# Loading, splitting and multiplying the second weight unit of the first projection in two halves

A Trainium2 kernel in raw Bass, reviewed for correctness before it was run.

## The reference

~~~python
import math
import jax, jax.numpy as jnp
from jax import lax
import numpy as np
D_MODEL = 1024
BATCH = 1
SEQ = 256
DEPTH = 2
CHUNK = 64
Q_BLOCK = 128
HEAD_DIM = 64
A_HEADS = 8
A_KV_HEADS = 2
A_WINDOW = 128
A_WINDOW_CHUNKS = A_WINDOW // CHUNK
B_HEADS = 8
FORGET_BIAS_INIT = 2.0
C_HEADS = D_MODEL // (2 * HEAD_DIM)
A_Q = A_HEADS * HEAD_DIM
A_KV = A_KV_HEADS * HEAD_DIM
B_W = B_HEADS * HEAD_DIM
EVEN_IN = A_Q + 2 * A_KV + 3 * B_W + B_HEADS
EVEN_MIX = A_Q + B_W
C_QK = 2 * C_HEADS * HEAD_DIM
C_V = C_HEADS * 2 * HEAD_DIM
ODD_IN = 2 * C_QK + C_V
D_FF = 2816
N_EXPERTS = 8
TOP_K = 2
D_FF_EXPERT = 3584
MOE_BLOCK = 256
N_EVEN = (DEPTH + 1) // 2
N_ODD = DEPTH // 2
ALPHA = (2.0 * DEPTH) ** 0.25
BETA = (8.0 * DEPTH) ** -0.25
LN_EPS = 1e-5
RMS_EPS = 1e-5
NEG_INF = -1e30
kernel_name = "hybrid_swa_fox_diffattn_moe_deepnorm"
def layer_norm(x, g, b):
    xf = x.astype(jnp.float32)
    mu = jnp.mean(xf, axis=-1, keepdims=True)
    var = jnp.mean(jnp.square(xf - mu), axis=-1, keepdims=True)
    return ((xf - mu) * lax.rsqrt(var + LN_EPS) * g + b).astype(x.dtype)
def alibi_slopes(n):
    return jnp.asarray(2.0 ** (-8.0 * np.arange(1, n + 1) / n), dtype=jnp.float32)
def swiglu(x, w_gate, w_up, w_down):
    return jnp.dot(jax.nn.silu(jnp.dot(x, w_gate)) * jnp.dot(x, w_up), w_down)
def sliding_window_sink_attention(q, k, v, sinks, slopes):
    bsz, seq, n_heads, dh = q.shape
    n_kv = k.shape[2]
    grp = n_heads // n_kv
    n_chunks = seq // CHUNK
    lead = (A_WINDOW_CHUNKS - 1) * CHUNK
    band = A_WINDOW_CHUNKS * CHUNK
    qc = q.reshape(bsz, n_chunks, CHUNK, n_kv, grp, dh)
    pad = ((0, 0), (lead, 0), (0, 0), (0, 0))
    kc = jnp.pad(k, pad).reshape(bsz, n_chunks + A_WINDOW_CHUNKS - 1, CHUNK, n_kv, dh)
    vc = jnp.pad(v, pad).reshape(bsz, n_chunks + A_WINDOW_CHUNKS - 1, CHUNK, n_kv, dh)
    kb = jnp.concatenate([kc[:, j:j + n_chunks] for j in range(A_WINDOW_CHUNKS)], axis=2)
    vb = jnp.concatenate([vc[:, j:j + n_chunks] for j in range(A_WINDOW_CHUNKS)], axis=2)
    s = jnp.einsum('bcikgd,bcjkd->bckgij', qc, kb).astype(jnp.float32) * (dh ** -0.5)
    qi = jnp.arange(CHUNK)[:, None]
    kj = jnp.arange(band)[None, :]
    dist = jnp.abs(qi - kj + lead).astype(jnp.float32)
    s = s - slopes.reshape(n_kv, grp, 1, 1) * dist
    key_pos = jnp.arange(n_chunks)[:, None] * CHUNK + jnp.arange(band)[None, :] - lead
    valid = (key_pos >= 0)[None, :, None, None, None, :]
    s = jnp.where(valid, s, NEG_INF)
    sink = sinks.astype(jnp.float32).reshape(1, 1, n_kv, grp, 1, 1)
    m = jnp.maximum(jnp.max(s, axis=-1, keepdims=True), sink)
    p = jnp.exp(s - m)
    probs = p / (jnp.sum(p, axis=-1, keepdims=True) + jnp.exp(sink - m))
    o = jnp.einsum('bckgij,bcjkd->bcikgd', probs.astype(v.dtype), vb)
    return o.reshape(bsz, seq, n_heads * dh)
def forgetting_attention(q, k, v, log_f):
    bsz, seq, n_heads, dh = q.shape
    cum = jnp.cumsum(log_f.astype(jnp.float32), axis=1).transpose(0, 2, 1)
    outs = []
    for blk in range(seq // Q_BLOCK):
        lo, hi = blk * Q_BLOCK, (blk + 1) * Q_BLOCK
        s = jnp.einsum('bihd,bjhd->bhij', q[:, lo:hi], k[:, :hi]).astype(jnp.float32) * (dh ** -0.5)
        s = s + cum[:, :, lo:hi, None] - cum[:, :, None, :hi]
        causal = jnp.arange(lo, hi)[:, None] >= jnp.arange(hi)[None, :]
        s = jnp.where(causal, s, NEG_INF)
        p = jax.nn.softmax(s, axis=-1)
        outs.append(jnp.einsum('bhij,bjhd->bihd', p.astype(v.dtype), v[:, :hi]))
    return jnp.concatenate(outs, axis=1).reshape(bsz, seq, n_heads * dh)
def differential_attention(q, k, v, lam, slopes):
    bsz, seq, _, n_heads, dh = q.shape
    outs = []
    for blk in range(seq // Q_BLOCK):
        lo, hi = blk * Q_BLOCK, (blk + 1) * Q_BLOCK
        s = jnp.einsum('biphd,bjphd->bphij', q[:, lo:hi], k[:, :hi]).astype(jnp.float32) * (dh ** -0.5)
        tpos = jnp.arange(lo, hi)[:, None]
        spos = jnp.arange(hi)[None, :]
        dist = jnp.abs(tpos - spos).astype(jnp.float32)
        s = s - slopes[:, None, None] * dist
        mask = (spos // CHUNK) <= (tpos // CHUNK)
        s = jnp.where(mask, s, NEG_INF)
        p = jax.nn.softmax(s, axis=-1)
        a = p[:, 0] - lam * p[:, 1]
        outs.append(jnp.einsum('bhij,bjhd->bihd', a.astype(v.dtype), v[:, :hi]))
    return jnp.concatenate(outs, axis=1)
def even_mixer(x, w_in, b_forget, sinks, w_out):
    bsz, seq, _ = x.shape
    h = jnp.dot(x, w_in)
    cuts = [A_Q, A_Q + A_KV, A_Q + 2 * A_KV, A_Q + 2 * A_KV + B_W,
            A_Q + 2 * A_KV + 2 * B_W, A_Q + 2 * A_KV + 3 * B_W]
    qa, ka, va, qb, kb, vb, fb = jnp.split(h, cuts, axis=-1)
    qa = qa.reshape(bsz, seq, A_HEADS, HEAD_DIM)
    ka = ka.reshape(bsz, seq, A_KV_HEADS, HEAD_DIM)
    va = va.reshape(bsz, seq, A_KV_HEADS, HEAD_DIM)
    qb = qb.reshape(bsz, seq, B_HEADS, HEAD_DIM)
    kb = kb.reshape(bsz, seq, B_HEADS, HEAD_DIM)
    vb = vb.reshape(bsz, seq, B_HEADS, HEAD_DIM)
    log_f = jax.nn.log_sigmoid((fb + b_forget).astype(jnp.float32))
    oa = sliding_window_sink_attention(qa, ka, va, sinks, alibi_slopes(A_HEADS))
    ob = forgetting_attention(qb, kb, vb, log_f)
    return jnp.dot(jnp.concatenate([oa, ob], axis=-1), w_out)
def odd_mixer(x, w_in, lq1, lk1, lq2, lk2, subln_g, w_out, lambda_init):
    bsz, seq, _ = x.shape
    h = jnp.dot(x, w_in)
    q, k, v = jnp.split(h, [C_QK, 2 * C_QK], axis=-1)
    q = q.reshape(bsz, seq, 2, C_HEADS, HEAD_DIM)
    k = k.reshape(bsz, seq, 2, C_HEADS, HEAD_DIM)
    v = v.reshape(bsz, seq, C_HEADS, 2 * HEAD_DIM)
    lam = (jnp.exp(jnp.sum(lq1.astype(jnp.float32) * lk1.astype(jnp.float32)))
           - jnp.exp(jnp.sum(lq2.astype(jnp.float32) * lk2.astype(jnp.float32))) + lambda_init)
    o = differential_attention(q, k, v, lam, alibi_slopes(C_HEADS)).astype(jnp.float32)
    o = o * lax.rsqrt(jnp.mean(jnp.square(o), axis=-1, keepdims=True) + RMS_EPS)
    o = (o * subln_g * (1.0 - lambda_init)).astype(x.dtype)
    return jnp.dot(o.reshape(bsz, seq, C_HEADS * 2 * HEAD_DIM), w_out)
def moe_swiglu(x, w_router, w_gate, w_up, w_down):
    bsz, seq, d = x.shape
    xt = x.reshape(-1, d)
    n_tok = xt.shape[0]
    n_assign = n_tok * TOP_K
    logits = jnp.dot(xt, w_router).astype(jnp.float32)
    top_logit, top_e = lax.top_k(logits, TOP_K)
    gate = jax.nn.softmax(top_logit, axis=-1)
    flat_e = top_e.reshape(-1).astype(jnp.int32)
    flat_tok = jnp.arange(n_assign, dtype=jnp.int32) // TOP_K
    order = jnp.argsort(flat_e)
    sorted_e = flat_e[order]
    sorted_tok = flat_tok[order]
    sorted_gate = gate.reshape(-1)[order]
    counts = jnp.bincount(flat_e, length=N_EXPERTS).astype(jnp.int32)
    padded_counts = ((counts + MOE_BLOCK - 1) // MOE_BLOCK) * MOE_BLOCK
    padded_end = jnp.cumsum(padded_counts)
    padded_start = padded_end - padded_counts
    start = jnp.cumsum(counts) - counts
    rank = jnp.arange(n_assign, dtype=jnp.int32) - start[sorted_e]
    dest = padded_start[sorted_e] + rank
    n_rows = n_assign + N_EXPERTS * MOE_BLOCK
    n_blocks = n_rows // MOE_BLOCK
    row_tok = jnp.zeros((n_rows,), jnp.int32).at[dest].set(sorted_tok)
    row_w = jnp.zeros((n_rows,), jnp.float32).at[dest].set(sorted_gate)
    block_e = jnp.minimum(
        jnp.searchsorted(padded_end, jnp.arange(n_blocks, dtype=jnp.int32) * MOE_BLOCK, side='right'),
        N_EXPERTS - 1).astype(jnp.int32)
    x_rows = xt[row_tok].reshape(n_blocks, MOE_BLOCK, d)
    def expert_block(args):
        xb, e = args
        return swiglu(xb, w_gate[e], w_up[e], w_down[e])
    y_rows = lax.map(expert_block, (x_rows, block_e)).reshape(n_rows, d)
    y_rows = y_rows * row_w[:, None].astype(y_rows.dtype)
    out = jax.ops.segment_sum(y_rows, row_tok, num_segments=n_tok)
    return out.reshape(bsz, seq, d)
def setup_inputs(seed: int = 0) -> dict:
    key = jax.random.key(seed)
    ks = iter(jax.random.split(key, 32))
    def nrm(shape, scale):
        return scale * jax.random.normal(next(ks), shape, jnp.float32)
    D = D_MODEL
    return {
        "x": nrm((BATCH, SEQ, D), 1.0),
        "e_w_in": nrm((N_EVEN, D, EVEN_IN), D ** -0.5),
        "e_b_forget": FORGET_BIAS_INIT + nrm((N_EVEN, B_HEADS), 0.1),
        "e_sinks": nrm((N_EVEN, A_HEADS), 0.5),
        "e_w_out": nrm((N_EVEN, EVEN_MIX, D), BETA * EVEN_MIX ** -0.5),
        "e_ln1_g": 1.0 + nrm((N_EVEN, D), 0.02),
        "e_ln1_b": nrm((N_EVEN, D), 0.02),
        "e_w_gate": nrm((N_EVEN, D, D_FF), D ** -0.5),
        "e_w_up": nrm((N_EVEN, D, D_FF), D ** -0.5),
        "e_w_down": nrm((N_EVEN, D_FF, D), BETA * D_FF ** -0.5),
        "e_ln2_g": 1.0 + nrm((N_EVEN, D), 0.02),
        "e_ln2_b": nrm((N_EVEN, D), 0.02),
        "o_w_in": nrm((N_ODD, D, ODD_IN), D ** -0.5),
        "o_lambda_q1": nrm((N_ODD, HEAD_DIM), 0.1),
        "o_lambda_k1": nrm((N_ODD, HEAD_DIM), 0.1),
        "o_lambda_q2": nrm((N_ODD, HEAD_DIM), 0.1),
        "o_lambda_k2": nrm((N_ODD, HEAD_DIM), 0.1),
        "o_subln_g": 1.0 + nrm((N_ODD, 2 * HEAD_DIM), 0.02),
        "o_w_out": nrm((N_ODD, C_V, D), BETA * C_V ** -0.5),
        "o_ln1_g": 1.0 + nrm((N_ODD, D), 0.02),
        "o_ln1_b": nrm((N_ODD, D), 0.02),
        "o_w_router": nrm((N_ODD, D, N_EXPERTS), D ** -0.5),
        "o_w_gate": nrm((N_ODD, N_EXPERTS, D, D_FF_EXPERT), D ** -0.5),
        "o_w_up": nrm((N_ODD, N_EXPERTS, D, D_FF_EXPERT), D ** -0.5),
        "o_w_down": nrm((N_ODD, N_EXPERTS, D_FF_EXPERT, D), BETA * D_FF_EXPERT ** -0.5),
        "o_ln2_g": 1.0 + nrm((N_ODD, D), 0.02),
        "o_ln2_b": nrm((N_ODD, D), 0.02),
    }
def reference(x, e_w_in, e_b_forget, e_sinks, e_w_out, e_ln1_g, e_ln1_b,
              e_w_gate, e_w_up, e_w_down, e_ln2_g, e_ln2_b,
              o_w_in, o_lambda_q1, o_lambda_k1, o_lambda_q2, o_lambda_k2, o_subln_g,
              o_w_out, o_ln1_g, o_ln1_b, o_w_router, o_w_gate, o_w_up, o_w_down,
              o_ln2_g, o_ln2_b):
    for layer in range(DEPTH):
        if layer % 2 == 0:
            i = layer // 2
            mix = even_mixer(x, e_w_in[i], e_b_forget[i], e_sinks[i], e_w_out[i])
            x = layer_norm(ALPHA * x + mix, e_ln1_g[i], e_ln1_b[i])
            ffn = swiglu(x, e_w_gate[i], e_w_up[i], e_w_down[i])
            x = layer_norm(ALPHA * x + ffn, e_ln2_g[i], e_ln2_b[i])
        else:
            i = layer // 2
            lambda_init = 0.8 - 0.6 * math.exp(-0.3 * layer)
            mix = odd_mixer(x, o_w_in[i], o_lambda_q1[i], o_lambda_k1[i], o_lambda_q2[i],
                            o_lambda_k2[i], o_subln_g[i], o_w_out[i], lambda_init)
            x = layer_norm(ALPHA * x + mix, o_ln1_g[i], o_ln1_b[i])
            ffn = moe_swiglu(x, o_w_router[i], o_w_gate[i], o_w_up[i], o_w_down[i])
            x = layer_norm(ALPHA * x + ffn, o_ln2_g[i], o_ln2_b[i])
    return x
_drawn_inputs = setup_inputs
def setup_inputs(seed=0):
    import zlib
    import numpy as np
    out = dict(_drawn_inputs(seed))
    spreads = {}
    factors = {'e_b_forget': 64.0,
     'e_sinks': 8.0,
     'o_lambda_q1': 3.264,
     'o_lambda_k1': 5.007,
     'o_lambda_q2': 3.233,
     'o_lambda_k2': 4.407,
     'o_subln_g': 7.521,
     'o_ln2_g': 7.793,
     'o_ln2_b': 7.844}
    for name, (base, spread) in spreads.items():
        noise = np.random.default_rng([zlib.crc32(name.encode()), seed]).standard_normal(out[name].shape)
        drawn = base * np.exp(spread * noise) if base else spread * noise
        out[name] = __import__('jax').numpy.asarray(drawn.astype(out[name].dtype))
    for name, factor in factors.items():
        out[name] = (out[name] * factor).astype(out[name].dtype)
    return out
~~~

## The kernel before

This version passed the check below.

Parts that the change does not touch are left out, as marked.

~~~python
from contextlib import ExitStack
import numpy as np
import concourse.bass as bass
from concourse import mybir
ALU = mybir.AluOpType
ACT = mybir.ActivationFunctionType
AX_X = mybir.AxisListType.X
F32 = mybir.dt.float32
F32R = mybir.dt.float32r
I32 = mybir.dt.int32
P = 128
D = 1024
TOK = 256
TB = TOK // P
KT = D // P
CHUNK = 64
DH = 64
HEADS = 8
A_Q, A_KV, B_W = 512, 128, 512
D_FF = 2816
N_EXP = 8
D_FFE = 3584
ALPHA = 4.0 ** 0.25
EPS = 1e-5
LAMBDA_INIT = 0.8 - 0.6 * float(np.exp(-0.3))
BIG = 3.0e38
UNIT = 2048
FC = D_FF // 256
EC = D_FFE // 512
U_IN_E, U_OUT, U_FFN, U_IN_O = 10, 4, 3 * FC, 12
K_OUT_E = U_IN_E
K_FFN = K_OUT_E + U_OUT
K_IN_O = K_FFN + U_FFN
K_OUT_O = K_IN_O + U_IN_O
N_DENSE = K_OUT_O + U_OUT
PER_EXP = 6 * EC
SPLIT_AHEAD = 3
N_MOE = N_EXP * PER_EXP
N_PASS1 = N_MOE + SPLIT_AHEAD
DENSE_SLOTS = 7
SLOTS = 14
assert N_DENSE % DENSE_SLOTS == 0 and PER_EXP % SLOTS == 0
assert N_DENSE % SPLIT_AHEAD == 0 and PER_EXP % SPLIT_AHEAD == 0
FFN_ORDER = []
# ... lines 45 to 47 left out
EXP_ORDER = []
# ... lines 49 to 53 left out
C_ID, C_TRI, C_QS, C_IOTA, C_REV, C_TOK, C_END = 0, 128, 384, 388, 516, 524, 526
BIAS_W = 384
B_A, B_B, B_C, B_END = 0, 384, 768, 1152
GROUPS = [("A", 0, 0), ("A", 1, 0), ("B", 0, 0), ("B", 1, 0),
          ("C", 0, 0), ("C", 0, 1), ("C", 1, 0), ("C", 1, 1)]
TR_BEFORE = [0]
for _kind, _qblk, _map in GROUPS:
    TR_BEFORE.append(TR_BEFORE[-1] + (2 * (_qblk + 1) if _kind != "C" or _map == 1 else 0))
WARM_START, WARM_FIRST, WARM_NORM, WARM_HEADS = 9, 7, 12, 2
WARM_ROUTE = (8, 8, 4, 3, 8)
# ... lines 64 to 78 left out
LAST_SLOT = moe_slot(N_MOE - SLOTS)[0]
TAIL_BANKS = (7, 4, 0, 2)
PICK_AT = (26, 29, 32, 35)
ROWS_AT = (0, 2, 4, 6, 8, 10, 12)
def trunk(nc, x_in, w_dense, w_moe, cst, bias_cst, vec_rows, sinks, b_forget, lam_rows, subln, w_router, out):
    with ExitStack() as ctx:
        def sb(name, shape, dt=F32):
            return ctx.enter_context(nc.sbuf_tensor(name, shape, dt))
        def sem(name):
            return ctx.enter_context(nc.semaphore(name))
# ... lines 89 to 121 left out
        cum_rows = nc.dram_tensor("cum_rows", (8, TOK), F32, kind="Internal").ap()
        pick_row = mx[:, 0, 0:2 * TB].bitcast(I32)
        pick_gate = rec[:, 0, 0:2 * TB]
        y_rows = nc.dram_tensor("y_rows", (N_EXP * P, D), F32, kind="Internal").ap()
        x_rows = nc.dram_tensor("x_rows", (TOK, D), F32, kind="Internal").ap()
# ... lines 127 to 136 left out
        S = [extra[:, 6144 + 2048 * i:8192 + 2048 * i].rearrange("p (h n) -> p h n", h=8) for i in range(2)]
# ... lines 138 to 140 left out
        PT = 2 * PT2 + [None, PT2[0], None, PT2[1]]
# ... lines 142 to 152 left out
        picked = [spare[:, D * i:D * i + D] for i in range(3)] + [y]
        xo = raw[:, (LAST_SLOT + 1) * UNIT:(LAST_SLOT + 2) * UNIT].rearrange("p (t n) -> p t n", t=TB)
        bias = work[:, 0:B_END]
        wr_raw = extra[:, 5712:5776].rearrange("p (k n) -> p k n", n=8)
        sub_g = work[:, B_END:B_END + 128]
        lam_in = extra[:, 5520:5712].rearrange("p (i n) -> p i n", n=DH)
        lam_in2 = biasb[:, 0, 0:DH]
        ohot = work[:, 1024:1280].rearrange("p (t s) -> p t s", t=TB)
        def out_half(t, nn):
            return t[:, 4 - 4 * nn:8 - 4 * nn, P:TOK]
        def expert_hidden(c, f):
            if c < EC - 1:
                return hth[:, f * P:(f + 1) * P], htl[:, f * P:(f + 1) * P]
            return xth[:, f, P:TOK], xtl[:, f, P:TOK]
        def expert_hidden_all(c):
            if c < EC - 1:
                return [t[:, :].rearrange("p (k n) -> p k n", k=4) for t in (hth, htl)]
            return [t[:, 0:4, P:TOK] for t in (xth, xtl)]
        def out_bank(nn):
            return ps[5 + nn][:, :].rearrange("p (k n) -> p k n", k=4)
        rt = [spare[:, 16 * i:16 * i + 16].rearrange("p (t n) -> p t n", t=TB) for i in range(16)]
        r1 = [spare[:, 256 + 2 * i:258 + 2 * i] for i in range(9)]
        ident = con[:, C_ID:C_ID + 128]
        tri = con[:, C_TRI:C_TRI + 128]
        ones = con[:, C_TRI + 128:C_TRI + 256]
        iota = con[:, C_IOTA:C_IOTA + 128]
        revidx = con[:, C_REV:C_REV + 8]
        ps = [ctx.enter_context(nc.psum_tensor(f"ps{i}", [P, 512], F32)) for i in range(8)]
        loaded = [sem(f"loaded{i}") for i in range(SLOTS)]
        first_in = sem("first_half_unit_in")
        first_hi = sem("first_half_unit_hi_ready")
        first_lo = sem("first_half_unit_lo_ready")
        c_in = sem("consts_in")
        x_here = [sem(f"x_block{tb}_in") for tb in range(TB)]
        small_in = sem("small_rows_in")
        tables_in = sem("bias_and_router_in")
        gb_in = sem("gain_bias_in")
        hi_rdy = sem("hi_ready")
        lo_rdy = sem("lo_ready")
        w_used = sem("w_used")
        src_rdy = sem("src_ready")
        x_half = sem("x_first_half_ready")
        y_left = sem("branch_sum_left_halves_ready")
        xt_ps = sem("xt_in_psum")
        xth_rdy = sem("xth_ready")
        xtl_rdy = sem("xtl_ready")
        in_ev = sem("proj_evacuated")
        s_ps = sem("scores_in_psum")
        s_max = sem("scores_biased")
        neg_rdy = sem("negmax_ready")
        e_rdy = sem("exp_ready")
        snk_exp = sem("sink_exp_ready")
        tr_ps = sem("probs_t_in_psum")
        pt_ev = sem("probs_t_ready")
        o_ps = sem("attn_out_in_psum")
        o_ev = sem("attn_out_ready")
# ... lines 209 to 273 left out
        OUT_BANKS = [(0,), (1,), (2,), (3,), None, (0, 1), None, (2, 3)]
# ... lines 275 to 280 left out
        BETWEEN = [{4: [("scores", 0, 4)], 5: [("turn", 0, 0), ("scores", 1, 0)],
# ... lines 282 to 284 left out
                    9: [("turn", 5, 0), ("scores", 6, 0)], 10: [("scores", 7, 0)],
                    11: [("values", 5, 12), ("turn", 7, 0)]}]
        def heads_in_psum(qblk):
            return [ps[OUT_BANKS[5 + 2 * qblk][h // 4]][:, (h % 4) * P:(h % 4) * P + P] for h in range(8)]
        VALUE_ORDER = (0, 1, 2, 3, 5, 7)
        SCORE_ORDER = (0, 2, 1, 3, 4, 6, 5, 7)
        def score_at(h):
            return ps[2 * (h % 2) + h // 4], (h // 2 % 2) * 256
        def unit(t, j):
            return t[:, j % SPLIT_AHEAD, :]
        def as_cols(t, j):
            return unit(t, j).rearrange("p (k n) -> p k n", k=KT)
        def as_rows(t, j):
            return unit(t, j).rearrange("p (k n) -> p k n", k=2)
        def as_half(t, j):
            return unit(t, j).rearrange("p (k n) -> p k n", k=4)
        def yb(tb, n):
            return ps[4 + 2 * tb + n]
        block = ctx.enter_context(nc.Block())
        @block.sync
        def _(sp):
            def load(src, s):
                sp.dma_start(raw[:, s * UNIT:(s + 1) * UNIT], src).then_inc(loaded[s], 16)
            sp.dma_start(x[:, 0, :], x_in[0, 0:P, :]).then_inc(x_here[0], 16)
            sp.dma_start(raw[:, 0:UNIT // 2], w_dense[0][:, 0:UNIT // 2]).then_inc(first_in, 16)
            sp.dma_start(x[:, 1, :], x_in[0, P:2 * P, :]).then_inc(x_here[1], 16)
            sp.dma_start(raw[:, UNIT // 2:UNIT], w_dense[0][:, UNIT // 2:UNIT]).then_inc(loaded[0], 16)
            for k in range(1, N_DENSE):
                if k >= DENSE_SLOTS:
                    sp.wait_ge(lo_rdy, k - DENSE_SLOTS + 1)
                load(w_dense[k], dense_slot(k)[0])
            for m in range(SLOTS):
                if m < DENSE_SLOTS - 1:
                    sp.wait_ge(o_ps, 6)
                elif m == DENSE_SLOTS - 1:
                    for tb in range(TB):
                        sp.wait_ge(src_rdy, 7 + tb)
                        sp.dma_start(x_rows[tb * P:(tb + 1) * P, :], x[:, tb, :]).then_inc(xr_out, 16)
                else:
                    sp.wait_ge(lo_rdy, N_DENSE + m - 2 * DENSE_SLOTS + 1)
                load(w_moe[m], moe_slot(m)[0])
            with sp.Fori(0, N_EXP - 1) as e:
                for j in range(PER_EXP):
                    if j == 4:
                        sp.wait_ge(ye_rdy, e * 2 + 1)
                        sp.dma_start(y_rows[bass.ds(e * P, P), :], y).then_inc(y_out, 16)
                    sp.wait_ge(lo_rdy, e * PER_EXP + (N_DENSE + j + 1))
                    load(w_moe[e * PER_EXP + (SLOTS + j)], moe_slot(SLOTS + j)[0])
            for m in range(SLOTS + (N_EXP - 1) * PER_EXP, N_MOE):
                if m == SLOTS + (N_EXP - 1) * PER_EXP + 4:
                    sp.wait_ge(ye_rdy, (N_EXP - 1) * 2 + 1)
                    sp.dma_start(y_rows[(N_EXP - 1) * P:N_EXP * P, :], y).then_inc(y_out, 16)
                sp.wait_ge(lo_rdy, N_DENSE + m - SLOTS + 1)
                load(w_moe[m], moe_slot(m)[0])
            def store(n):
                for tb in range(TB):
                    for c, done, before in ((slice(0, 512), x_half, 6), (slice(512, D), src_rdy, 8)):
                        sp.wait_ge(done, before + 2 * n + tb + 1)
                        sp.dma_start(out[0, tb * P:(tb + 1) * P, c], xo[:, tb, c]).then_inc(stored, 16)
            sp.wait_ge(flag_rdy, 1)
            more = sp.value_load(flag[0:1, 0:1], min_val=0, max_val=1)
            store(0)
            with sp.If(more > 0):
                sp.wait_ge(stored, 64)
                for m in range(SLOTS):
                    load(w_moe[m], moe_slot(m)[0])
                with sp.Fori(N_EXP, 2 * N_EXP - 1) as e:
                    for j in range(PER_EXP):
                        sp.wait_ge(lo_rdy, e * PER_EXP + (N_DENSE + j + 1))
                        load(w_moe[(e - N_EXP) * PER_EXP + (SLOTS + j)], moe_slot(SLOTS + j)[0])
                for m in range(SLOTS + (N_EXP - 1) * PER_EXP, N_PASS1):
                    sp.wait_ge(lo_rdy, N_DENSE + N_MOE + m - SLOTS + 1)
                    load(w_moe[m], moe_slot(m)[0])
                store(1)
                sp.wait_ge(stored, 128)
            with sp.Else():
                sp.wait_ge(stored, 64)
        @block.gpsimd
        def _(pool):
# ... lines 364 to 367 left out
            pool.dma_start(sub_g, subln.partition_broadcast(P)).then_inc(small_in, 16)
            pool.wait_ge(loaded[1], 16)
            pool.dma_start(bias, bias_cst).then_inc(tables_in, 16)
            pool.dma_start(wr_raw, w_router).then_inc(tables_in, 16)
# ... lines 372 to 378 left out
            def gather_rows(n):
                pool.wait_ge(ix_rdy, n)
                pool.wait_ge(ga_ps, n)
                pool.indirect_dma_start(out=xg, out_offset=None, in_=x_rows[:, :],
                                        in_offset=bass.IndirectOffsetOnAxis(ap=slot_tok[:, 0:1], axis=0),
                                        bounds_check=TOK - 1, oob_is_err=False).then_inc(ga_in, 16)
            pool.wait_ge(s_max, 8 * len(GROUPS))
            pool.memset(y, 0.0).then_inc(ye_rdy, 1)
# ... lines 387 to 392 left out
            for i in range(2 * TB):
                pool.indirect_dma_start(out=picked[i], out_offset=None, in_=y_rows[:, :],
                                        in_offset=bass.IndirectOffsetOnAxis(ap=pick_row[:, i:i + 1], axis=0),
                                        bounds_check=N_EXP * P - 1, oob_is_err=False).then_inc(pick_in, 16)
            pool.wait_ge(lo_rdy, N_DENSE + N_MOE - SLOTS + 1)
            pool.dma_start(gb_last, vec_rows[3].partition_broadcast(P)).then_inc(gb_in, 16)
            pool.wait_ge(flag_rdy, 1)
            more = pool.value_load(flag[0:1, 0:1], min_val=0, max_val=1)
            with pool.If(more > 0):
                for n in range(N_EXP, 2 * N_EXP + 1):
                    gather_rows(n)
                pool.wait_ge(lo_rdy, N_DENSE + N_MOE + N_PASS1)
                pool.dma_start(gb_last, vec_rows[3].partition_broadcast(P)).then_inc(gb_in, 16)
            with pool.Else():
                pool.nop()
        @block.tensor
        def _(pe):
            mm = pe.matmul
            def three(o, lh, ll, rh, rl, start, stop):
                mm(o, lh, rh, start=start, stop=False)
                mm(o, lh, rl, start=False, stop=False)
                return mm(o, ll, rh, start=False, stop=stop)
            def keep_warm(n, bank, tile=ident):
                for _ in range(n):
                    mm(ps[bank][:, 0:P], tile, tile, start=True, stop=True)
            def turn(t, tiles=range(4), wait=True):
                src = acc if t in (1, 4) else x
                for j in tiles:
# ... lines 421 to 438 left out
                if wait:
                    turned(t, tiles[-1])
            def turned(t, i):
                pe.wait_ge(xth_rdy, 4 * t + i + 1)
                pe.wait_ge(xtl_rdy, 4 * t + i + 1)
            def to_rows(k, bank):
                h, l = as_cols(whi, k), as_cols(wlo, k)
                for b in range(2):
                    for kt in range(KT):
                        c = slice(b * P, b * P + P)
                        r = three(ps[bank][:, b * TOK:(b + 1) * TOK], h[:, kt, c], l[:, kt, c],
                                  xth[:, kt, :], xtl[:, kt, :], kt == 0, kt == KT - 1)
                return r
            def to_rows_wide(k, bank):
                h, l = as_cols(whi, k), as_cols(wlo, k)
                for b in range(2):
                    for kt in range(KT):
                        c = slice(b * P, b * P + P)
                        mm(ps[bank + b][:, :], h[:, kt, c], xt[:, kt, :, :], start=kt == 0, stop=False)
                        r = mm(ps[bank + b][:, 0:TOK], l[:, kt, c], xth[:, kt, :], start=False, stop=kt == KT - 1)
                return r
            def to_cols(k, bank, n, blocks=range(TB)):
                h, l = as_cols(whi, k), as_cols(wlo, k)
                for tb in blocks:
                    for kt in range(KT):
                        t = slice(tb * P, tb * P + P)
                        r = three(ps[bank][:, tb * 256:tb * 256 + n], xth[:, kt, t], xtl[:, kt, t],
                                  h[:, kt, 0:n], l[:, kt, 0:n], kt == 0, kt == KT - 1)
                return r
            def first_cols():
                h, l = as_cols(whi, 0), as_cols(wlo, 0)
                pe.wait_ge(first_lo, 1)
                for half in range(2):
                    if half == 1:
                        pe.wait_ge(lo_rdy, 1)
                    for tb in range(TB):
                        if half == 0 and tb == 1:
                            turn(0, (2, 3))
                        for kt in range(4 * half, 4 * half + 4):
                            t = slice(tb * P, tb * P + P)
                            r = three(ps[4][:, tb * 256:tb * 256 + 256], xth[:, kt, t], xtl[:, kt, t],
                                      h[:, kt, :], l[:, kt, :], tb == 0 and kt == 0, tb == 1 and kt == KT - 1)
                return r
            def project(k0, kinds):
                g = 0 if k0 == 0 else 4
                seen = 0 if k0 == 0 else U_IN_E
                for i, width in enumerate(kinds):
                    k = k0 + i
                    if i >= 2:
                        pe.wait_ge(in_ev, seen + i - 1)
                    if k:
                        pe.wait_ge(lo_rdy, k + 1)
                    r = first_cols() if k == 0 else to_cols(k, 4 + i % 2, width) if width else to_rows(k, 4 + i % 2)
                    r.then_inc(w_used, 1)
                    if k == 3:
                        cumulate()
                    for what, j, n in BETWEEN[g // 4].get(i, ()):
                        if n:
                            pe.wait_ge(in_ev, seen + n)
                        if what == "scores":
                            scores(j)
                        if what == "turn":
                            turn_probs(j)
                        if what == "values":
                            values(j)
            def scores(g):
                kind, qblk, mp = GROUPS[g]
                nk = P * (qblk + 1)
                q_cols = slice(qblk * P, qblk * P + P)
                if g in (2, 4):
                    pe.wait_ge(o_ev, g)
                elif g:
                    pe.wait_ge(s_max, 8 * g)
                for h in SCORE_ORDER:
                    rows = slice(64 * (h % 2), 64 * (h % 2) + 64)
                    if kind == "A":
                        q, kk = qa[rows, h // 2, q_cols], ka[rows, int(h // 4 != h % 2), 0:nk]
# ... lines 516 to 524 left out
            def cumulate():
# ... lines 526 to 531 left out
                mm(o[:, P:TOK], logf[:, 0, :], ones, start=True, stop=False)
                mm(o[:, P:TOK], logf[:, 1, :], tri, start=False, stop=True).then_inc(cum_ps, 1)
            def turn_probs(g):
                n = TR_BEFORE[g]
# ... lines 536 to 583 left out
            def out_rows(k0, u, tb):
                pe.wait_ge(lo_rdy, k0 + u + 1)
                mix(k0 + u, tb, u == 0, u == U_OUT - 1,
                    lambda r2, tb: xth[:, 2 * u + r2, tb * P:(tb + 1) * P],
# ... lines 588 to 633 left out
            for i, (what, c) in enumerate(FFN_ORDER):
                k = K_FFN + i
                pe.wait_ge(lo_rdy, k + 1)
                if what == "down":
                    if c < FC - 2:
# ... lines 639 to 678 left out
            pe.wait_ge(xtl_rdy, 4 * 5 + 2)
            logits(0, xtl).then_inc(lg_ps, 1)
            pe.wait_ge(xth_rdy, 4 * 5 + 4)
            logits(1, xth)
            pe.wait_ge(xtl_rdy, 4 * 5 + 4)
            logits(1, xtl).then_inc(lg_ps, 1)
            chosen = rt[10]
            pe.wait_ge(sel_rdy, 1)
# ... lines 687 to 746 left out
            def expert(e, last=False, again=False):
# ... lines 748 to 759 left out
                for j, (what, c, half) in enumerate(EXP_ORDER):
                    if j == 0:
                        pe.wait_ge(ga_hi, e + 1)
                        pe.wait_ge(ga_lo, e + 1)
                    pe.wait_ge(lo_rdy, e * PER_EXP + (N_DENSE + j + 1))
                    if what == "down":
                        if half == 0:
# ... lines 767 to 823 left out
        def _(act):
            A = act.activation
            def hi(wait, used, j, slot):
                act.wait_ge(loaded[slot], wait)
                if used is not None:
                    act.wait_ge(w_used, used)
                A(unit(whi, j), raw[:, slot * UNIT:(slot + 1) * UNIT], ACT.Copy).then_inc(hi_rdy, 1)
            def split(k):
                s, n = dense_slot(k)
                hi(16 * n, k - SPLIT_AHEAD + 1 if k >= SPLIT_AHEAD else None, k, s)
            def splits(k):
                if k + 2 not in (K_FFN, K_IN_O, N_DENSE):
                    split(k + SPLIT_AHEAD)
            def turned(t, tiles=range(4)):
                for i in tiles:
                    tb, half, bank = tile_of(t, i)
                    act.wait_ge(xt_ps, 4 * t + i + 1)
                    A(xth[:, 4 * half:4 * half + 4, tb * P:(tb + 1) * P],
                      ps[bank][:, :].rearrange("p (k n) -> p k n", k=4), ACT.Copy).then_inc(xth_rdy, 1)
            chained = [0]
            def link(r):
# ... lines 845 to 870 left out
            def probs_out(g):
# ... lines 872 to 876 left out
                for kt in range(GROUPS[g][1] + 1):
                    for half in range(2):
                        act.wait_ge(tr_ps, n + 1)
                        A(PT[g][:, kt, half * 512:(half + 1) * 512], ps[prob_banks(g)[half]][:, :],
                          ACT.Copy).then_inc(pt_ev, 1)
                        n += 1
            def between(layer, i):
# ... lines 884 to 895 left out
            def evac_even(i):
                b = ps[4 + i % 2][:, :].rearrange("p (b t) -> p b t", b=2)
                act.wait_ge(w_used, i + 1)
                if i == 0:
                    A(ve[:, :, 0:A_KV], b[:, :, 0:A_KV], ACT.Copy)
                    r = A(fz[:, 0, :].rearrange("p (t n) -> p t n", t=TB), b[:, :, A_KV:A_KV + 8], ACT.Copy)
                elif i < 3:
                    for s in range(2):
                        blk = 2 * (i - 1) + s
                        r = A(qa[:, blk, :], b[:, s, :], ACT.Copy, scale=con[:, C_QS + blk:C_QS + blk + 1])
                elif i == 3:
                    r = A(ka[:, :, :], b, ACT.Copy)
                elif i < 6:
                    r = A(qb[:, 2 * (i - 4):2 * (i - 4) + 2, :], b, ACT.Copy, scale=DH ** -0.5)
                elif i < 8:
                    r = A(kb[:, 2 * (i - 6):2 * (i - 6) + 2, :], b, ACT.Copy)
                else:
                    r = A(ve[:, :, A_KV + (i - 8) * 256:A_KV + (i - 7) * 256], b, ACT.Copy)
                r.then_inc(in_ev, 1)
            def evac_odd(i):
                b = ps[4 + i % 2][:, :].rearrange("p (b t) -> p b t", b=2)
                act.wait_ge(w_used, K_IN_O + i + 1)
                if i >= 8:
                    r = A(vo[:, :, (i - 8) * 256:(i - 7) * 256], b, ACT.Copy)
                else:
                    blk = 4 * (i // 4) + 2 * (i % 2)
                    if i % 4 < 2:
                        for s in range(2):
                            r = A(qo[:, blk + s, :], b[:, s, :], ACT.Copy,
                                  scale=con[:, C_QS + (blk + s) % 4:C_QS + (blk + s) % 4 + 1])
                    else:
                        r = A(ko[:, blk:blk + 2, :], b, ACT.Copy)
                r.then_inc(in_ev, 1)
            act.dma_start(con[:, :], cst).then_inc(c_in, 16)
            act.wait_ge(c_in, 16)
            A(lam[:, 0:1], con[:, 0:1], ACT.Copy)
            turned(0, (0, 1))
            act.wait_ge(first_in, 16)
            A(whi[:, 0, 0:UNIT // 2], raw[:, 0:UNIT // 2], ACT.Copy).then_inc(first_hi, 1)
            turned(0, (2, 3))
            act.wait_ge(loaded[0], 16)
            A(whi[:, 0, UNIT // 2:UNIT], raw[:, UNIT // 2:UNIT], ACT.Copy).then_inc(hi_rdy, 1)
            split(1)
            split(2)
            for k in range(N_DENSE):
                if k < U_IN_E:
                    evac_even(k)
                if K_IN_O <= k < K_OUT_O:
                    evac_odd(k - K_IN_O)
                if k == K_FFN - 1:
                    norm(k, 0, 2)
                if K_FFN <= k < K_IN_O:
                    what, c = FFN_ORDER[k - K_FFN]
                    if what == "gate":
                        act.wait_ge(w_used, k + 1)
                        if c:
                            act.wait_ge(f_lo, c)
                        for b in range(2):
                            A(gate_sum[:, b, :], ps[b][:, TOK:], ACT.Copy).then_inc(f_part, 1)
                        act.wait_ge(f_gate, c + 1)
                        A(htmp[:, :], htmp[:, :], ACT.Silu).then_inc(f_silu, 1)
                    if what == "up":
                        act.wait_ge(w_used, k + 1)
                        if c:
                            act.wait_ge(f_h, c)
                        for b in range(2):
                            A(up_sum[:, b, :], ps[2 + b][:, TOK:], ACT.Copy).then_inc(f_part, 1)
                    n = hidden_after(what, c)
                    if n is not None:
                        act.wait_ge(w_used, k + 1)
                        act.wait_ge(f_h, n + 1)
                        A(hidden(n)[0], gate_sum, ACT.Copy).then_inc(f_hi, 1)
                if k == K_IN_O - 1:
                    norm(k, 1, 3)
                if k == N_DENSE - 1:
                    norm(k, 2, 5)
                if k == 3:
                    act.wait_ge(cum_ps, 2)
                    A(cum_t, ps[7][0:8, 0:TOK], ACT.Copy).then_inc(cum_rdy, 1)
                if k not in (U_IN_E - 1, N_DENSE - 1):
                    splits(k)
# ... lines 977 to 987 left out
                if k == 3:
                    act.wait_ge(tables_in, 2 * 16)
                    A(wrh, wr_raw, ACT.Copy).then_inc(wr_h, 1)
                if k == U_IN_E - 1:
                    even_end()
# ... lines 993 to 1014 left out
            def hidden_hi(e, c):
                act.wait_ge(m_tr, e * EC + (c + 1))
                A(expert_hidden_all(c)[0], ps[4][:, :].rearrange("p (k n) -> p k n", k=4), ACT.Copy).then_inc(m_hi, 1)
            def expert(e, last=False, again=False):
                for j, (what, c, half) in enumerate(EXP_ORDER):
# ... lines 1020 to 1024 left out
                    if j == PER_EXP - 1:
                        if last:
                            act.wait_ge(y_half, 1)
                            A(out_half(xth, 0), out_bank(0), ACT.Copy).then_inc(ye_rdy, 1)
                        act.wait_ge(w_used, e * PER_EXP + (N_DENSE + j + 1))
                        if not (last or again):
                            act.wait_ge(y_out, e * 16 + 16)
                        for nn in range(1 if last else 0, 2):
                            A(out_half(xth, nn) if last or again else y[:, nn * 512:(nn + 1) * 512].rearrange(
                                "p (k n) -> p k n", k=4), out_bank(nn), ACT.Copy).then_inc(ye_rdy, 1)
                    if j == 6 and last:
                        A(acc[:, :, :], x[:, :, :], ACT.Copy, scale=ALPHA).then_inc(acc_rdy, 1)
                    if j < PER_EXP - 3 or not last:
                        hi(e * (16 * (PER_EXP // SLOTS)) + 16 * n, e * PER_EXP + (N_DENSE + j + 1), j, s)
                    if j == 6 and (last or again):
                        act.wait_ge(oht_ps, e - (N_EXP - 2))
                        A(ohot_t[:, :], ps[7][:, 0:256], ACT.Copy).then_inc(oht_rdy, 1)
                    if (what, half) == ("up", 1) and c < EC - 1:
                        gated(e, j, c)
# ... lines 1044 to 1079 left out
        def _(dve):
# ... lines 1081 to 1085 left out
            def lo(count, j, slot):
                dve.wait_ge(hi_rdy, count)
                dve.tensor_tensor(unit(wlo, j), raw[:, slot * UNIT:(slot + 1) * UNIT],
                                  unit(whi, j).bitcast(F32), ALU.subtract).then_inc(lo_rdy, 1)
            def split(k):
                lo(k + 1, k, dense_slot(k)[0])
            def splits(k):
                if k + 2 not in (K_FFN, K_IN_O, N_DENSE):
                    split(k + SPLIT_AHEAD)
            def turned(t, tiles=range(4)):
                for i in tiles:
                    tb, half, bank = tile_of(t, i)
                    part = (slice(None), slice(4 * half, 4 * half + 4), slice(tb * P, (tb + 1) * P))
                    dve.wait_ge(xth_rdy, 4 * t + i + 1)
                    dve.tensor_tensor(xtl[part], ps[bank][:, :].rearrange("p (k n) -> p k n", k=4),
                                      xth[part].bitcast(F32), ALU.subtract).then_inc(xtl_rdy, 1)
            def score_max(g):
                kind, qblk, _ = GROUPS[g]
# ... lines 1104 to 1197 left out
            def norm_sum(k, n, tb):
                for h in range(2):
# ... lines 1200 to 1203 left out
                    else:
                        dve.wait_ge(w_used, k + 1)
                    c = slice(h * 512, h * 512 + 512)
                    dve.scalar_tensor_tensor(out=acc[:, tb, c], in0=x[:, tb, c], scalar=ALPHA,
                                             in1=yb(tb, h)[:, :], op0=ALU.mult, op1=ALU.add,
                                             accum_out=stats[:, tb, h:h + 1]).then_inc(added, 1)
                dve.wait_ge(added, 4 * n + 2 * tb + 2)
                negated_mean(tb)
            def norm_end(n, tb, roots, gb):
                if tb == 0:
                    dve.wait_ge(gb_in, 16 * (n + 1))
                dve.wait_ge(mean_rdy, 2 * n + tb + 1)
                link(dve.scalar_tensor_tensor(out=x[:, tb, :], in0=acc[:, tb, :], scalar=stats[:, tb, 3:4],
                                              in1=gb[:, 0, :], op0=ALU.add, op1=ALU.mult))
                dve.wait_ge(std_rdy, roots + tb + 1)
                link(dve.reciprocal(std[:, tb, 0:1], std[:, tb, 0:1]))
                for c, done in ((slice(0, 512), x_half), (slice(512, D), src_rdy)):
                    dve.scalar_tensor_tensor(out=x[:, tb, c], in0=x[:, tb, c], scalar=std[:, tb, 0:1],
                                             in1=gb[:, 1, c], op0=ALU.mult, op1=ALU.add).then_inc(done, 1)
            def norm(k, n, roots, t):
                norm_sum(k, n, 0)
                norm_end(n, 0, roots, gb_extra)
                norm_sum(k, n, 1)
                norm_end(n, 1, roots, gb_extra)
                turned(t)
                if k < N_DENSE - 1:
                    split(k - 1 + SPLIT_AHEAD)
            dve.memset(htmp[:, 0:P], 0.0).then_inc(zeroed, 1)
            link(dve.memset(eps[:, :], EPS))
            dve.wait_ge(c_in, 16)
            for tiles, part, ready, done in (((0, 1), slice(0, UNIT // 2), first_hi, first_lo),
                                             ((2, 3), slice(UNIT // 2, UNIT), hi_rdy, lo_rdy)):
                turned(0, tiles)
                dve.wait_ge(ready, 1)
                dve.tensor_tensor(wlo[:, 0, part], raw[:, part], whi[:, 0, part].bitcast(F32), ALU.subtract).then_inc(done, 1)
            split(1)
            split(2)
            for k in range(N_DENSE):
                if k < U_IN_E:
                    between(0, k)
                if K_IN_O <= k < K_OUT_O:
                    between(1, k - K_IN_O)
                if k == K_FFN - 1:
                    norm(k, 0, 0, 2)
                if K_FFN <= k < K_IN_O:
                    what, c = FFN_ORDER[k - K_FFN]
                    if what != "down":
                        n0, o, done = (0, gate_sum, f_gate) if what == "gate" else (2, up_sum, f_up)
                        for b in range(2):
                            dve.wait_ge(f_part, 4 * c + n0 + b + 1)
                            r = dve.tensor_tensor(o[:, b, :], ps[n0 + b][:, 0:TOK], o[:, b, :], ALU.add)
                        r.then_inc(done, 1)
                    if what == "up":
                        dve.wait_ge(f_up, c + 1)
                        dve.wait_ge(f_silu, c + 1)
                        dve.tensor_tensor(gate_sum, gate_sum, up_sum, ALU.mult).then_inc(f_h, 1)
                    n = hidden_after(what, c)
                    if n is not None:
                        h, l = hidden(n)
                        dve.wait_ge(f_hi, n + 1)
                        dve.tensor_tensor(l, gate_sum, h.bitcast(F32), ALU.subtract).then_inc(f_lo, 1)
                if k == K_IN_O - 1:
                    norm(k, 1, 2, 3)
# ... lines 1267 to 1270 left out
                if k == 1:
# ... lines 1272 to 1298 left out
                    dve.tensor_tensor(logf[:, :, :], fz[:, 8, :].rearrange("p (t n) -> p t n", t=TB),
                                      fz[:, 7, :].rearrange("p (t n) -> p t n", t=TB), ALU.subtract).then_inc(fg_v, 1)
                if k == 3:
                    dve.wait_ge(tables_in, 2 * 16)
                    dve.wait_ge(cum_ps, 1)
                    link(dve.tensor_copy(cumtok[:, :, :], ps[6][:, 0:16].rearrange("p (t n) -> p t n", t=TB)))
                    dve.wait_ge(wr_h, 1)
                    dve.tensor_tensor(wrl, wr_raw, wrh.bitcast(F32), ALU.subtract).then_inc(wr_l, 1)
                if k == 5:
                    dve.wait_ge(cum_in, 16)
# ... lines 1309 to 1334 left out
            for tb in range(TB):
# ... lines 1336 to 1342 left out
                dve.scalar_tensor_tensor(out=chosen[:, tb, :], in0=cand[:, tb, :], scalar=r1[5][:, tb:tb + 1],
                                         in1=oh1[:, tb, :], op0=ALU.is_equal, op1=ALU.add).then_inc(sel_rdy, 1)
            dve.tensor_tensor(r1[2], r1[1], r1[0], ALU.subtract).then_inc(top_v, 1)
            dve.memset(gates[:, :, 0:1], 0.0)
            dve.memset(posm[:, :, 16:17], -1.0)
# ... lines 1348 to 1391 left out
            def hidden_lo(e, c):
                dve.wait_ge(m_hi, e * EC + (c + 1))
                h, l = expert_hidden_all(c)
                dve.tensor_tensor(l, ps[4][:, :].rearrange("p (k n) -> p k n", k=4), h.bitcast(F32),
                                  ALU.subtract).then_inc(m_lo, 1)
            def picked_sum(i):
                if i == 0:
# ... lines 1399 to 1480 left out
            def last_norm(n):
# ... lines 1482 to 1490 left out
                for tb in range(TB):
                    dve.wait_ge(std_rdy, 2 * n + 2 + tb + 1)
                    link(dve.reciprocal(std[:, tb, 0:1], std[:, tb, 0:1]))
                    for c, done in ((slice(0, 512), x_half), (slice(512, D), src_rdy)):
                        dve.scalar_tensor_tensor(out=xo[:, tb, c], in0=xo[:, tb, c], scalar=std[:, tb, 0:1],
                                                 in1=gb_last[:, 1, c], op0=ALU.mult, op1=ALU.add).then_inc(done, 1)
            with dve.Fori(0, N_EXP - 1) as e:
                expert(e)
# ... lines 1499 to 1572 left out
def kernel(**inputs):
# ... lines 1574 to 1594 left out
    args = [nc.dram_tensor(k, v.shape, mybir.dt.from_np(v.dtype), kind="ExternalInput").ap()
            for k, v in arrays.items()]
    out = nc.dram_tensor("out", (1, TOK, D), F32, kind="ExternalOutput").ap()
# ... lines 1598 to 1601 left out
~~~

## The change

The first projection already starts on half of weight unit 0 while the other half is still arriving. This change gives unit 1 the same treatment: two half-unit DMAs, a high and a low part made per half, and a `second_rows` routine that runs contraction blocks 0 to 3 before it waits for blocks 4 to 7. The tensor engine should then wait less at the start of the kernel. Units from 2 on keep the whole-unit path.

~~~diff
--- before.py
+++ after.py
@@ -178,11 +178,11 @@
         iota = con[:, C_IOTA:C_IOTA + 128]
         revidx = con[:, C_REV:C_REV + 8]
         ps = [ctx.enter_context(nc.psum_tensor(f"ps{i}", [P, 512], F32)) for i in range(8)]
         loaded = [sem(f"loaded{i}") for i in range(SLOTS)]
-        first_in = sem("first_half_unit_in")
-        first_hi = sem("first_half_unit_hi_ready")
-        first_lo = sem("first_half_unit_lo_ready")
+        first_in = [sem(f"first_half_of_unit{k}_in") for k in range(2)]
+        first_hi = sem("first_halves_of_units_hi_ready")
+        first_lo = sem("first_halves_of_units_lo_ready")
         c_in = sem("consts_in")
         x_here = [sem(f"x_block{tb}_in") for tb in range(TB)]
         small_in = sem("small_rows_in")
         tables_in = sem("bias_and_router_in")
@@ -305,12 +305,14 @@
         def _(sp):
             def load(src, s):
                 sp.dma_start(raw[:, s * UNIT:(s + 1) * UNIT], src).then_inc(loaded[s], 16)
             sp.dma_start(x[:, 0, :], x_in[0, 0:P, :]).then_inc(x_here[0], 16)
-            sp.dma_start(raw[:, 0:UNIT // 2], w_dense[0][:, 0:UNIT // 2]).then_inc(first_in, 16)
+            sp.dma_start(raw[:, 0:UNIT // 2], w_dense[0][:, 0:UNIT // 2]).then_inc(first_in[0], 16)
             sp.dma_start(x[:, 1, :], x_in[0, P:2 * P, :]).then_inc(x_here[1], 16)
             sp.dma_start(raw[:, UNIT // 2:UNIT], w_dense[0][:, UNIT // 2:UNIT]).then_inc(loaded[0], 16)
-            for k in range(1, N_DENSE):
+            sp.dma_start(raw[:, UNIT:UNIT + UNIT // 2], w_dense[1][:, 0:UNIT // 2]).then_inc(first_in[1], 16)
+            sp.dma_start(raw[:, UNIT + UNIT // 2:2 * UNIT], w_dense[1][:, UNIT // 2:UNIT]).then_inc(loaded[1], 16)
+            for k in range(2, N_DENSE):
                 if k >= DENSE_SLOTS:
                     sp.wait_ge(lo_rdy, k - DENSE_SLOTS + 1)
                 load(w_dense[k], dense_slot(k)[0])
             for m in range(SLOTS):
@@ -478,18 +480,30 @@
                             t = slice(tb * P, tb * P + P)
                             r = three(ps[4][:, tb * 256:tb * 256 + 256], xth[:, kt, t], xtl[:, kt, t],
                                       h[:, kt, :], l[:, kt, :], tb == 0 and kt == 0, tb == 1 and kt == KT - 1)
                 return r
+            def second_rows():
+                h, l = as_cols(whi, 1), as_cols(wlo, 1)
+                pe.wait_ge(first_lo, 2)
+                for half in range(2):
+                    if half == 1:
+                        pe.wait_ge(lo_rdy, 2)
+                    for b in range(2):
+                        for kt in range(4 * half, 4 * half + 4):
+                            c = slice(b * P, b * P + P)
+                            r = three(ps[5][:, b * TOK:(b + 1) * TOK], h[:, kt, c], l[:, kt, c],
+                                      xth[:, kt, :], xtl[:, kt, :], b == 0 and kt == 0, b == 1 and kt == KT - 1)
+                return r
             def project(k0, kinds):
                 g = 0 if k0 == 0 else 4
                 seen = 0 if k0 == 0 else U_IN_E
                 for i, width in enumerate(kinds):
                     k = k0 + i
                     if i >= 2:
                         pe.wait_ge(in_ev, seen + i - 1)
-                    if k:
+                    if k > 1:
                         pe.wait_ge(lo_rdy, k + 1)
-                    r = first_cols() if k == 0 else to_cols(k, 4 + i % 2, width) if width else to_rows(k, 4 + i % 2)
+                    r = first_cols() if k == 0 else second_rows() if k == 1 else to_cols(k, 4 + i % 2, width) if width else to_rows(k, 4 + i % 2)
                     r.then_inc(w_used, 1)
                     if k == 3:
                         cumulate()
                     for what, j, n in BETWEEN[g // 4].get(i, ()):
@@ -929,14 +943,17 @@
             act.dma_start(con[:, :], cst).then_inc(c_in, 16)
             act.wait_ge(c_in, 16)
             A(lam[:, 0:1], con[:, 0:1], ACT.Copy)
             turned(0, (0, 1))
-            act.wait_ge(first_in, 16)
+            act.wait_ge(first_in[0], 16)
             A(whi[:, 0, 0:UNIT // 2], raw[:, 0:UNIT // 2], ACT.Copy).then_inc(first_hi, 1)
             turned(0, (2, 3))
             act.wait_ge(loaded[0], 16)
             A(whi[:, 0, UNIT // 2:UNIT], raw[:, UNIT // 2:UNIT], ACT.Copy).then_inc(hi_rdy, 1)
-            split(1)
+            act.wait_ge(first_in[1], 16)
+            A(whi[:, 1, 0:UNIT // 2], raw[:, UNIT:UNIT + UNIT // 2], ACT.Copy).then_inc(first_hi, 1)
+            act.wait_ge(loaded[1], 16)
+            A(whi[:, 1, UNIT // 2:UNIT], raw[:, UNIT + UNIT // 2:2 * UNIT], ACT.Copy).then_inc(hi_rdy, 1)
             split(2)
             for k in range(N_DENSE):
                 if k < U_IN_E:
                     evac_even(k)
@@ -1230,14 +1247,16 @@
                     split(k - 1 + SPLIT_AHEAD)
             dve.memset(htmp[:, 0:P], 0.0).then_inc(zeroed, 1)
             link(dve.memset(eps[:, :], EPS))
             dve.wait_ge(c_in, 16)
-            for tiles, part, ready, done in (((0, 1), slice(0, UNIT // 2), first_hi, first_lo),
-                                             ((2, 3), slice(UNIT // 2, UNIT), hi_rdy, lo_rdy)):
-                turned(0, tiles)
-                dve.wait_ge(ready, 1)
-                dve.tensor_tensor(wlo[:, 0, part], raw[:, part], whi[:, 0, part].bitcast(F32), ALU.subtract).then_inc(done, 1)
-            split(1)
+            for k in range(2):
+                for half, ready, done in ((0, first_hi, first_lo), (1, hi_rdy, lo_rdy)):
+                    if k == 0:
+                        turned(0, (2 * half, 2 * half + 1))
+                    part = slice(half * UNIT // 2, (half + 1) * UNIT // 2)
+                    dve.wait_ge(ready, k + 1)
+                    dve.tensor_tensor(wlo[:, k, part], raw[:, k * UNIT + part.start:k * UNIT + part.stop],
+                                      whi[:, k, part].bitcast(F32), ALU.subtract).then_inc(done, 1)
             split(2)
             for k in range(N_DENSE):
                 if k < U_IN_E:
                     between(0, k)
~~~

## The check

The check is the build for the chip, then a run in the instruction-level simulator with its race detector on. The run must end, and the outputs must be finite and agree with the reference within bounds. The ways it can end:

A. it passes
B. a data race: two accesses to the same memory (SBUF, PSUM or DRAM) that nothing orders, a PSUM bank conflict among them
C. a semaphore race: a wait that different increments can meet, or an increment or clear that is not ordered with a wait and can change what the wait sees
D. deadlock or hang: instructions wait on each other for ever, whether the build finds the cycle, the simulator stops, or the run times out
E. NaN or inf turns up in an output or on the way
F. wrong values: finite, but they differ from the reference by more than the check allows
G. a read of memory that was never written or still holds another tile's data, or an access out of bounds
H. the build refuses the kernel: no space, an operand or instruction that the hardware rules do not allow, or a check of the builder such as low-precision accumulation
I. the chip stops the program with an error

## The review, before the run

**PSUM accumulation in `second_rows` (least trusted place).** The old `to_rows` finished columns 0:256 of `ps[5]` before it opened 256:512. The halves now interleave both column groups in one bank. A second start flag there would clear the first group's written-bits, a rule the Trainium skill's page "PSUM — Partial Sum Buffer" describes.
- The code passes `b == 0 and kt == 0` as start, so only the very first matmul clears the bank. All 128 output partitions are written, so every quadrant is cleared.
- The first matmul of `b == 1` finds clear bits and overwrites. The half-1 matmuls of both groups find set bits and add.
- Each column range receives kt 0..7 in the old order with the same three products. `first_cols` already uses this idiom in `ps[4]`.

**Half boundaries.** `as_cols` views 2048 columns as 8 x 256, so columns 0:1024 are exactly kt 0..3. On DVE, `half * UNIT // 2` gives 0 and 1024. Raw offsets for k = 1 are 2048:3072 and 3072:4096, matching the ACT copies and both DMAs.

**Counts.**
- `first_hi`: ACT raises it to 1 (unit 0) and 2 (unit 1). DVE waits for `k + 1`.
- `first_lo`: DVE raises it to 1 and 2. PE waits for 1, then 2.
- `hi_rdy` and `lo_rdy`: still one increment per unit, on the second half. `split(2)` therefore still expects `hi_rdy` 3 and yields `lo_rdy` 3.
- `loaded[1]`: still 16 for unit 1, so the later wait for unit 8 and the pool's `wait_ge(loaded[1], 16)` keep their meaning. The pool wait precedes loads into other buffers and does not need unit 1's first half.
- `first_in` has one semaphore per half load, so no two DMAs in flight share one.

**Order of data.**
- PE reads the first halves of `whi` and `wlo` after `first_lo` 2. DVE raised that after waiting on ACT's `first_hi` 2. The second halves follow `lo_rdy` 2 in the same way.
- `xth` and `xtl` for all tokens are ready: `turn(0, (2, 3))` inside `first_cols` waits for both counts to reach 4. That also closes the transposes' bank reads before `ps[5]` is written.

**Reuse.**
- Raw slot 1 is refilled by unit 8 after `lo_rdy` 2. DVE's first-half read precedes its second-half read in the same queue, and ACT's reads precede both through `first_hi` and `hi_rdy`. Unit 0 and slot 0 relied on the same order before.
- `whi` unit 1 is overwritten by unit 4 after `w_used` 2, which rides on the last matmul of `second_rows`. `wlo` follows through `hi_rdy` 5.
- `ps[5]` is read by `evac_even(1)` after `w_used` 2. PE writes it again at i = 3 after `in_ev` 2.

**Deadlock.** SP issues x0, w0a, x1, w0b, w1a, w1b with no waits. ACT and DVE take the halves in the same order. PE's waits ask only for increments that do not depend on `second_rows`. No cycle appears.

**Dispatch.** `if k > 1` drops only unit 1's whole-unit wait, which `second_rows` makes itself. For the odd layer k is at least `K_IN_O`, so neither special routine runs. Unit 1 is a row projection, because `evac_even(1)` fills `qa` with b-major halves. Bank 5 equals `4 + i % 2`.

**Build.** The change adds one semaphore, and operand shapes match those of `to_rows`. A remaining use of `first_in` as a single semaphore in an unseen line would stop the build; every visible use is converted.

Chances: A 94%, B 1.5%, C 0.5%, D 1%, E 0.3%, F 1%, G 0.3%, H 1.2%, I 0.2%.

Forecast: A

## The result

The version passed the check. It also gave the right result on a Trainium2 chip.

## An earlier try

An earlier version of this change failed with a semaphore race:

~~~text
SemaphoreRace: Activation (I-6400) waits for semaphore $114 first_halves_of_units_in >= 16, which can be met by SP (I-53) (incremented it to 16) and also by SP (I-56) (incremented it to 32): on hardware the wait may pass after either.
~~~

From that version to this one:

~~~diff
--- before.py
+++ after.py
@@ -173,19 +173,19 @@
         rt = [spare[:, 16 * i:16 * i + 16].rearrange("p (t n) -> p t n", t=TB) for i in range(16)]
         r1 = [spare[:, 256 + 2 * i:258 + 2 * i] for i in range(9)]
         ident = con[:, C_ID:C_ID + 128]
         tri = con[:, C_TRI:C_TRI + 128]
         ones = con[:, C_TRI + 128:C_TRI + 256]
         iota = con[:, C_IOTA:C_IOTA + 128]
         revidx = con[:, C_REV:C_REV + 8]
         ps = [ctx.enter_context(nc.psum_tensor(f"ps{i}", [P, 512], F32)) for i in range(8)]
         loaded = [sem(f"loaded{i}") for i in range(SLOTS)]
-        first_in = sem("first_halves_of_units_in")
+        first_in = [sem(f"first_half_of_unit{k}_in") for k in range(2)]
         first_hi = sem("first_halves_of_units_hi_ready")
         first_lo = sem("first_halves_of_units_lo_ready")
         c_in = sem("consts_in")
         x_here = [sem(f"x_block{tb}_in") for tb in range(TB)]
         small_in = sem("small_rows_in")
         tables_in = sem("bias_and_router_in")
         gb_in = sem("gain_bias_in")
         hi_rdy = sem("hi_ready")
         lo_rdy = sem("lo_ready")
@@ -300,22 +300,22 @@
             return unit(t, j).rearrange("p (k n) -> p k n", k=4)
         def yb(tb, n):
             return ps[4 + 2 * tb + n]
         block = ctx.enter_context(nc.Block())
         @block.sync
         def _(sp):
             def load(src, s):
                 sp.dma_start(raw[:, s * UNIT:(s + 1) * UNIT], src).then_inc(loaded[s], 16)
             sp.dma_start(x[:, 0, :], x_in[0, 0:P, :]).then_inc(x_here[0], 16)
-            sp.dma_start(raw[:, 0:UNIT // 2], w_dense[0][:, 0:UNIT // 2]).then_inc(first_in, 16)
+            sp.dma_start(raw[:, 0:UNIT // 2], w_dense[0][:, 0:UNIT // 2]).then_inc(first_in[0], 16)
             sp.dma_start(x[:, 1, :], x_in[0, P:2 * P, :]).then_inc(x_here[1], 16)
             sp.dma_start(raw[:, UNIT // 2:UNIT], w_dense[0][:, UNIT // 2:UNIT]).then_inc(loaded[0], 16)
-            sp.dma_start(raw[:, UNIT:UNIT + UNIT // 2], w_dense[1][:, 0:UNIT // 2]).then_inc(first_in, 16)
+            sp.dma_start(raw[:, UNIT:UNIT + UNIT // 2], w_dense[1][:, 0:UNIT // 2]).then_inc(first_in[1], 16)
             sp.dma_start(raw[:, UNIT + UNIT // 2:2 * UNIT], w_dense[1][:, UNIT // 2:UNIT]).then_inc(loaded[1], 16)
             for k in range(2, N_DENSE):
                 if k >= DENSE_SLOTS:
                     sp.wait_ge(lo_rdy, k - DENSE_SLOTS + 1)
                 load(w_dense[k], dense_slot(k)[0])
             for m in range(SLOTS):
                 if m < DENSE_SLOTS - 1:
                     sp.wait_ge(o_ps, 6)
                 elif m == DENSE_SLOTS - 1:
@@ -938,24 +938,24 @@
                             r = A(qo[:, blk + s, :], b[:, s, :], ACT.Copy,
                                   scale=con[:, C_QS + (blk + s) % 4:C_QS + (blk + s) % 4 + 1])
                     else:
                         r = A(ko[:, blk:blk + 2, :], b, ACT.Copy)
                 r.then_inc(in_ev, 1)
             act.dma_start(con[:, :], cst).then_inc(c_in, 16)
             act.wait_ge(c_in, 16)
             A(lam[:, 0:1], con[:, 0:1], ACT.Copy)
             turned(0, (0, 1))
-            act.wait_ge(first_in, 16)
+            act.wait_ge(first_in[0], 16)
             A(whi[:, 0, 0:UNIT // 2], raw[:, 0:UNIT // 2], ACT.Copy).then_inc(first_hi, 1)
             turned(0, (2, 3))
             act.wait_ge(loaded[0], 16)
             A(whi[:, 0, UNIT // 2:UNIT], raw[:, UNIT // 2:UNIT], ACT.Copy).then_inc(hi_rdy, 1)
-            act.wait_ge(first_in, 32)
+            act.wait_ge(first_in[1], 16)
             A(whi[:, 1, 0:UNIT // 2], raw[:, UNIT:UNIT + UNIT // 2], ACT.Copy).then_inc(first_hi, 1)
             act.wait_ge(loaded[1], 16)
             A(whi[:, 1, UNIT // 2:UNIT], raw[:, UNIT + UNIT // 2:2 * UNIT], ACT.Copy).then_inc(hi_rdy, 1)
             split(2)
             for k in range(N_DENSE):
                 if k < U_IN_E:
                     evac_even(k)
                 if K_IN_O <= k < K_OUT_O:
                     evac_odd(k - K_IN_O)
~~~

## Which parts matter

Each of these was run through the same check:

- the change without its part at lines 938 to 1239 (from `split(1)`) of the kernel before: deadlocked ("DeadlockException: Deadlock detected! / simulate(): machine quiescent with 51 timeline(s) still parked — deadlock: /   core 0 I-1258: parked on SemWait { wait: SyncWait { sync_type: semaphore, id: 146, ant_name: Some("cum_t_ready"), wait_mode: sem_ge_imm, wait_value: Some(1), wait_reg: None }, receive_overhead_ns: 8 }")

## Why

**Two first-half loads in flight.** SP issues the first halves of units 0 and 1 with no wait between them. The earlier try counted both on one semaphore and was refused: the wait for 16 "can be met by SP (I-53) (incremented it to 16) and also by SP (I-56) (incremented it to 32)".

The Trainium skill's page "DMA: Bandwidth & Descriptors" explains it. The engines of one DMA post their increments separately, so a later DMA's early increments can fill an earlier one's count. ACT could then split unit 0's first half before all of it had landed.

The passing version gives each load its own semaphore: `first_in = [sem(f"first_half_of_unit{k}_in") for k in range(2)]`, with a wait of 16 on each. Between the two tries only the declaration, the two increments and the two waits differ, so this settles the point.

**Compute counters may still be shared.** In the printed lines `first_hi` is raised only by ACT and `first_lo` only by DVE, each one instruction at a time. DVE's `dve.wait_ge(ready, k + 1)` asks for 1, then 2. PE asks for `first_lo` 1 in `first_cols` and 2 in `second_rows`. The check accepts both.

**Producer and consumer must change together.** With the part at lines 938 to 1239 left out, ACT and DVE split unit 1 whole through `split(1)`, and `first_hi` and `first_lo` stop at 1.
- On PE, `pe.wait_ge(first_lo, 2)` in `second_rows` stands before unit 1's `r.then_inc(w_used, 1)` and before `cumulate()` at `k == 3`.
- On ACT, `evac_even(1)` waits for `w_used` 2, and it stands before the `k == 3` block that raises `cum_rdy`.
- So PE waits for an increment that no line makes, and ACT waits for PE.

The tool reported a deadlock and named a wait on `cum_t_ready`. That agrees with this chain if `cum_rdy` is the semaphore of that name; its declaration and the line that waits there are left out above. The printed text does not name PE's wait, so that link comes from the code.

**One PSUM bank, two interleaved column groups.** `second_rows` visits columns 0:256 and 256:512 of `ps[5]` for kt 0..3, then returns to both for kt 4..7. The start flag is `b == 0 and kt == 0`, so one matmul clears the bank's written-bits. The first matmul of `b == 1` overwrites on clear bits, and everything later in each range adds.

Keeping `kt == 0` alone from `to_rows` would clear the bits again at `b == 1`. The kt 4 matmul of `b == 0` would then replace the sum of kt 0..3 in columns 0:256 (not run).

**Whole-unit bookkeeping.** Only the second half raises `hi_rdy`, `lo_rdy` and `loaded[1]`, once each. So `split(2)` still waits for `hi_rdy` 3, and unit 8's refill of slot 1 still waits for `lo_rdy` 2. DVE reads the first half of `raw` before the second in its own queue. Raising `lo_rdy` on both halves would have let later waits on `lo_rdy` pass one increment early (not run).

**Reuse.** `w_used` 2 rides on the last matmul of `second_rows`. It guards both the evacuation of `ps[5]` and the overwriting of `whi` by unit 4.

**Not settled.** No run isolates the start flags, and no timing is shown, so the intended gain is unmeasured here. The run with the part left out also has ACT waiting only on `loaded[1]` for both halves of unit 1. Its message reports only the deadlock.

## On a chip

A simulator pass leaves open how the separate engine completions of two DMAs in flight interleave on hardware; that they can mix on one semaphore rests on the skill page "DMA: Bandwidth & Descriptors". This version also gave the right result on a Trainium2 chip, but nothing shown tells how often it ran or how long it took.

## The review in hindsight

The forecast was right. The step that mattered most was "`first_in` has one semaphore per half load, so no two DMAs in flight share one." The earlier try, which shared one, was refused for exactly that.

The counts line, "PE waits for 1, then 2", also agrees with a run: with DVE's side and ACT's handling of unit 1 left as before, it deadlocked.

The review ranked the interleaved start flags in `ps[5]` as least trusted and worked them out correctly. The passing run agrees with that, but no run above changes the flags, so its ranking is neither confirmed nor refuted. It gave the DMA semaphore one line and did not say why sharing would fail, which was the point that had decided an earlier try.

## What to carry to other kernels

When a load is cut into pieces that are in flight together and waited for one by one, give each piece its own DMA semaphore: a higher threshold on a shared one does not make the lower wait safe. When a consumer starts to wait on a finer-grained counter, check that its producer, and each producer upstream of that one, raises its own counter to the value waited for, or the wait never ends. When accumulation groups that share 32-partition quadrants of a PSUM bank are interleaved, one way that works, that of `second_rows`, is to set the start flag only on the first matmul issued in each 32-partition quadrant of that bank and the stop flag only on the last one there, check that the matmuls with the start flag write every quadrant the groups use, and keep the groups' columns disjoint.
